# A change to a kernel

A Trainium2 kernel in raw Bass. Each change is traced through the code before it is run; then its result is given, and at the end why.

## The inputs

From the reference program:

~~~python
D_MODEL = 1024
BATCH = 1
SEQ = 1024
DEPTH = 2
DEC_BATCH = 1
DEC_SEQ = 256
PAST_LEN = 128
N_EVEN = (DEPTH + 1) // 2
N_ODD = DEPTH // 2
D_FF = 4 * D_MODEL
EPS = 1e-6
GDN_HEADS = 4
GDN_DK = 128
GDN_DV = 128
GDN_CONV = 5
GDN_CHUNK = 64
GDN_W = GDN_HEADS * GDN_DV
GDN_COLS = 4 * GDN_W + 4 * GDN_HEADS
RWKV_HEADS = 8
RWKV_N = 64
RWKV_W = RWKV_HEADS * RWKV_N
RWKV_DECAY_LORA = 64
RWKV_AAA_LORA = 64
RWKV_GATE_LORA = 128
RWKV_LN_EPS = 64e-5
RWKV_COLS = 3 * RWKV_W + 2 * RWKV_DECAY_LORA + 2 * RWKV_AAA_LORA + RWKV_GATE_LORA
P_EVEN = GDN_COLS + RWKV_COLS
MLA_HEADS = 8
MLA_Q_LORA = 256
MLA_KV_LORA = 128
MLA_NOPE = 128
MLA_ROPE = 64
MLA_V = 128
ROPE_BASE = 10000.0
Q_BLOCK = 128
P_ODD = MLA_Q_LORA + MLA_KV_LORA + MLA_ROPE
kernel_name = 'hybrid_gdn_rwkv7_mla_encoder'
~~~

The reference program's inputs, by name, type and shape:

~~~text
x_prompt: float32 [1, 1024, 1024]
x_sample: float32 [1, 256, 1024]
norm_mix_pre: float32 [2, 1024]
norm_mix_post: float32 [2, 1024]
norm_ffn_pre: float32 [2, 1024]
norm_ffn_post: float32 [2, 1024]
w_ff1: float32 [2, 1024, 4096]
w_ff2: float32 [2, 4096, 1024]
w_in_even: float32 [1, 1024, 3984]
w_out_even: float32 [1, 1024, 1024]
gdn_conv: float32 [1, 5, 1536]
gdn_A_log: float32 [1, 2, 4]
gdn_dt_bias: float32 [1, 2, 4]
gdn_o_norm: float32 [1, 128]
rwkv_mu: float32 [1, 2, 1920]
rwkv_w0: float32 [1, 2, 512]
rwkv_w2: float32 [1, 2, 64, 512]
rwkv_a0: float32 [1, 2, 512]
rwkv_a2: float32 [1, 2, 64, 512]
rwkv_g2: float32 [1, 128, 512]
rwkv_k_k: float32 [1, 512]
rwkv_k_a: float32 [1, 512]
rwkv_r_k: float32 [1, 8, 64]
rwkv_ln_g: float32 [1, 512]
rwkv_ln_b: float32 [1, 512]
w_in_odd: float32 [1, 1024, 448]
mla_q_norm: float32 [1, 256]
mla_w_q_b: float32 [1, 256, 1536]
mla_kv_norm: float32 [1, 128]
mla_w_kv_b: float32 [1, 128, 2048]
w_out_odd: float32 [1, 1024, 1024]
~~~

## The kernel

This version passes the check below. Parts that the changes do not touch are left out, as marked.

~~~python
import math
from contextlib import ExitStack
import numpy as np
import concourse.bass as bass
from concourse import mybir
F32 = mybir.dt.float32
F32R = mybir.dt.float32r
ACT = mybir.ActivationFunctionType
ALU = mybir.AluOpType
AX = mybir.AxisListType
P = 128
D = 1024
KB = D // P
T_PROMPT, T_SAMPLE = 1024, 256
NT = T_PROMPT + T_SAMPLE
TILES = NT // P
TILES_P = T_PROMPT // P
D_FF = 4 * D
EPS = 1e-6
GH, GD = 4, 128
GW = GH * GD
RH, RN = 8, 64
RW = RH * RN
# ... lines 24 to 32 left out
SPAN = T_PROMPT + PAD + T_SAMPLE
PIECES = ((0, 512), (512, 512), (1024, 256))
LEVELS = 7
MH, NOPE, ROPE, MV = 8, 128, 64, 128
Q_LORA, KV_LORA = 256, 128
NORM_WEIGHTS = ("norm_mix_pre", "norm_mix_post", "norm_ffn_pre", "norm_ffn_post")
# ... lines 39 to 42 left out
class Chain:
    def __init__(self, eng, sem, i=None, per=0, before=0):
        self.eng, self.sem, self.i, self.per, self.before, self.n = eng, sem, i, per, before, 0
# ... lines 46 to 49 left out
    def done(self):
        assert self.i is None or self.n == self.per, (self.sem, self.n, self.per)
class Env:
    def __init__(self, nc, stack, tag):
        self.nc, self.stack, self.tag, self.made = nc, stack, tag, []
    def sb(self, name, shape, dtype=F32):
        return self.stack.enter_context(self.nc.sbuf_tensor(f"{self.tag}_{name}", shape, dtype))
    def pair(self, name, shape):
        return [self.sb(f"{name}_{part}", shape, F32R) for part in ("high", "low")]
    def banks(self, n):
        return [self.stack.enter_context(self.nc.psum_tensor(f"{self.tag}_bank{i}", [P, 512], F32)) for i in range(n)]
    def sem(self, name):
        sem = self.sems.enter_context(self.nc.semaphore(f"{self.tag}_{name}"))
        self.made.append(sem)
        return sem
def token_tiles(prompt, sample):
    return tuple(v[0].rearrange("(t p) d -> p t d", p=P) for v in (prompt, sample))
def product(pe, out, stationary, moving, start, stop):
    pe.matmul(out, stationary[0], moving[0], start=start, stop=False)
    pe.matmul(out, stationary[0], moving[1], start=False, stop=False)
# ... lines 70 to 78 stand in the diff
    gpost, gpre = gain_ps[0], gain_ps[-1]
    eps = E.sb("eps", [P, 1])
    h = [E.sb(f"h{j}", [P, D]) for j in range(2)]
    squares = E.sb("squares", [P, D])
    sq1, rt1, rc1, sq2, rt2, rc2 = (E.sb(n, [P, TILES]) for n in ("sq1", "rt1", "rc1", "sq2", "rt2", "rc2"))
    ps = [E.stack.enter_context(nc.psum_tensor(f"{E.tag}_ps{j}", [P, KB, P], F32)) for j in range(2)]
    (gains, eps_set, mix_squares, mix_root, mix_inverse, mix_scaled, x_updated, x_squares, x_root, x_inverse, h_ready,
     turned, high_done, low_done) = (
        E.sem(n) for n in ("gains", "eps_set", "mix_squares", "mix_root", "mix_inverse", "mix_scaled", "x_updated",
# ... lines 88 to 93 stand in the diff
        return v[:, t:t + 1]
    def part(t):
        return slice(None), slice(None), slice(t * P, (t + 1) * P)
    with nc.Block() as block:
        @block.sync
        def _(sp):
            def load(t):
                dst = x_old[t % AHEAD][:, :] if mixed else X[:, t, :]
                sp.dma_start(dst, of(x_src, t)).then_inc(loaded[t % AHEAD], 16)
            load(0)
# ... lines 104 to 110 stand in the diff
                        load(t + AHEAD)
                    sp.dma_start(of(x_dst, t), X[:, t, :]).then_inc(stored, 16)
                sp.wait_ge(stored, 16 * TILES)
            else:
                for t in range(1, TILES):
                    if t >= AHEAD:
                        sp.wait_ge(loaded[t % AHEAD], 16 * (t // AHEAD))
                    load(t)
        @block.scalar
        def _(act):
            def mix_root_of(t):
                act.activation(squares[:, :], X[:, t, :], ACT.Square, accum_out=col(sq1, t)).then_inc(mix_squares, 1)
                act.wait_ge(mix_squares, t + 1)
                act.activation(col(rt1, t), col(sq1, t), ACT.Sqrt, bias=eps[:, :], scale=1.0 / D).then_inc(mix_root, 1)
            def x_root_of(t):
                if mixed:
# ... lines 127 to 133 stand in the diff
                act.wait_ge(turned, t + 1)
                act.activation(hT[0][part(t)], ps[t % 2][:, :, :], ACT.Copy).then_inc(high_done, 1)
            act.wait_ge(eps_set, 1)
            for t in range(-2, TILES):
                if mixed and t + 2 < TILES:
# ... lines 139 to 145 stand in the diff
            if mixed:
# ... lines 147 to 153 stand in the diff
                dve.wait_ge(mix_root, t + 1)
                dve.reciprocal(col(rc1, t), col(rt1, t)).then_inc(mix_inverse, 1)
                dve.wait_ge(mix_inverse, t + 1)
                dve.scalar_tensor_tensor(X[:, t, :], X[:, t, :], col(rc1, t), gpost[:, :], ALU.mult, ALU.mult).then_inc(mix_scaled, 1)
            def rows(t):
# ... lines 159 to 164 stand in the diff
            def low(t):
                dve.wait_ge(high_done, t + 1)
                dve.tensor_tensor(hT[1][part(t)], ps[t % 2][:, :, :], hT[0][part(t)].bitcast(F32), ALU.subtract).then_inc(low_done, 1)
            dve.memset(eps[:, :], EPS).then_inc(eps_set, 1)
            dve.wait_ge(gains, 1)
            for t in range(-2, TILES):
                if t == -1:
                    dve.wait_ge(gains, len(gain_in))
                if mixed and t + 2 < TILES:
# ... lines 174 to 181 stand in the diff
            for i, first in enumerate(gain_in):
                for k in range(KB):
# ... lines 184 to 190 stand in the diff
                        pe.wait_ge(low_done, t - 1)
                    for k in range(KB):
                        last = pe.transpose(ps[t % 2][:, k, :], h[t % 2][:, k * P:(k + 1) * P], ident[:, :])
                    last.then_inc(turned, 1)
def in_projections(nc, E, hT, w_in, gates, conv_w, mu, o_norm_w, conv_dst, shift_dst, z_dst):
    CONV, SHIFT = CONV_BLOCKS // 3, RWKV_BLOCKS // 3
    TURNS = CONV + SHIFT
# ... lines 198 to 204 left out
    mixed = [E.sb(f"mixed{j}", [P, SPAN]) for j in range(3)]
# ... lines 206 to 212 left out
    bank = E.banks(8)
    BANK = (0, 1, 2, 3, 4, 5, 6, 7, 2)
    w_loaded = [E.sem(f"w_loaded{j}") for j in range(3)]
    stored = [E.sem(f"stored{j}") for j in range(3)]
    z_stored = [E.sem(f"z_stored{j}") for j in range(2)]
    w_high, w_low, multiplied, copied, taps_done, silu_done, conv_chain, shift_chain, zeroed, taps_loaded, setup_chain = (
        E.sem(n) for n in ("w_high", "w_low", "multiplied", "copied", "taps_done", "silu_done", "conv_chain", "shift_chain",
                           "zeroed", "taps_loaded", "setup_chain"))
    z_loaded, o_norm_loaded, z_w_high, z_w_low, z_product, z_silu, z_done, ab_done = (
        E.sem(n) for n in ("z_loaded", "o_norm_loaded", "z_w_high", "z_w_low", "z_product", "z_silu", "z_done", "ab_done"))
    wv = w_in.rearrange("(k p) n -> p k n", p=P)
    CREDIT = 3
    with nc.Block() as block:
        @block.sync
        def _(sp):
            def load(j, col):
                sp.dma_start(w_raw[j][:, :, :], wv[:, :, col]).then_inc(w_loaded[j], 16)
# ... lines 230 to 303 left out
            def low(i):
                for j in range(3):
                    pool.wait_ge(w_high, 3 * i + j + 1)
                    pool.tensor_tensor(w[j][1][:, :, :], w_raw[j][:, :, :], w[j][0][:, :, :].bitcast(F32),
                                       ALU.subtract).then_inc(w_low, 1)
# ... lines 309 to 356 left out
        def _(dve):
# ... lines 358 to 387 left out
            with dve.Fori(0, SHIFT) as i:
                mix(i, i + CONV, shift_tap, 3, Chain(dve, shift_chain, i, 3 * 2))
            dve.wait_ge(o_norm_loaded, 16)
            for t in range(TILES):
                dve.wait_ge(z_silu, 2 * t + 2)
                dve.tensor_copy(gates[:, t, :], bank[2 * (t % 4) + 1][:, REST:H]).then_inc(ab_done, 1)
                zh = z[t % 2][:, :].rearrange("p (h n) -> p h n", n=GD)
# ... lines 395 to 425 stand in the diff
                sp.wait_ge(w2_low, i + 1)
# ... lines 427 to 473 stand in the diff
                high(UP - 1)
# ... lines 475 to 524 stand in the diff
    qkv = two("qkv", [P, CONV_BLOCKS, P])
    rk = two("rk", [P, RWKV_BLOCKS, P])
    squares = two("squares", [P, 3 * GH, P])
    root = two("root", [NORMS, P])
    fb = two("fb", [P, 3, GH, P])
    fd = [two(f"fd{d}", [P, 2, RB, P]) for d in range(2)]
    tb = two("tb", [P, 5, GW])
# ... lines 532 to 534 left out
        two(n, [P, RB, P]) for n in ("kk_raw", "k_a_part", "k_rest", "r_weighed", "rksum"))
# ... lines 536 to 538 left out
    w2, a2, g2 = (E.sb(n, [P, RW]) for n in ("w2", "a2", "g2"))
# ... lines 540 to 546 left out
    bank = E.banks(8)
# ... lines 548 to 873 left out
def mix_scopes(nc, phase, dram, ins, acc, gates, ident, conv_fm, shift_fm, z_tm, stop):
# ... lines 875 to 878 left out
    with ExitStack() as own:
        def sb(name, shape):
            return own.enter_context(nc.sbuf_tensor(name, shape, F32))
        eps = sb("eps", [P, 1])
# ... lines 883 to 896 left out
    AHEAD = 3
# ... lines 898 to 902 left out
    X = [Xp[quad[g]][:, slot[g], :, :] for g in range(G)]
# ... lines 904 to 941 left out
    ps = E.stack.enter_context(nc.psum_tensor(f"{E.tag}_ps", [P, 8, 512], F32))
# ... lines 943 to 983 left out
    def mixed_halves(pair, m, first, h=None):
        n, rows = 1 << m, pair[:, :, :, :]
# ... lines 986 to 993 left out
        rows = pair[:, :, :, :]
# ... lines 995 to 997 left out
        rows = ident[:, :]
# ... lines 999 to 1094 left out
            def turn(i, n, d, src):
                if n > 0:
                    pe.wait_ge(s["turned_out"], 4 * i + n)
                for k in range(RB):
                    last = pe.transpose(ps[:, 0, k * P:(k + 1) * P], src[d][:, k, :], ident[:, :])
                last.then_inc(s["turned"], 1)
# ... lines 1101 to 1703 left out
    ps = [E.stack.enter_context(nc.psum_tensor(f"{E.tag}_ps{j}", [P, 2, 512], F32)) for j in range(4)]
    params, eps_set, centred, squared, summed, rooted, inverse, dve_chain, act_chain, pool_chain, used_g, used_r = (
        E.sem(n) for n in ("params", "eps_set", "centred", "squared", "summed", "rooted", "inverse", "dve_chain",
                           "act_chain", "pool_chain", "used_g", "used_r"))
    w_high, w_low, turned, high_done, low_done, multiplied, done = (
        E.sem(n) for n in ("w_high", "w_low", "turned", "high_done", "low_done", "multiplied", "done"))
    loaded = [E.sem(f"loaded{j}") for j in range(2)]
# ... lines 1711 to 1720 left out
            def load(t):
                j = t % 2
                sp.dma_start(z[j][:, :], z_tm[t]).then_inc(loaded[j], 16)
                sp.dma_start(gb[j][:, :, :].rearrange("p a n -> p (a n)"), tm_both[t][:, 3 * GW:5 * GW]).then_inc(loaded[j], 16)
# ... lines 1725 to 1737 left out
            def turn(t):
                pe.wait_ge(used_r, t + 1)
                pe.wait_ge(used_g, t + 1)
                if t >= 2:
                    pe.wait_ge(low_done, t - 1)
                for k in range(KB):
                    last = pe.transpose(ps[t % 2][:, k // 4, (k % 4) * P:(k % 4 + 1) * P], mix[:, t, k * P:(k + 1) * P], ident[:, :])
                last.then_inc(turned, 1)
# ... lines 1746 to 1800 left out
        def _(pool):
            link = Chain(pool, pool_chain)
            def scale(t):
                j, og = t % 2, heads_g(t)
                pool.wait_ge(inverse, t + 1)
                pool.wait_ge(loaded[j], 32 * (t // 2) + 32)
                link(pool.tensor_tensor(og, og, bc(stat[j][:, 0:GH], GD), ALU.mult))
                pool.tensor_tensor(og, og, z[j][:, :].rearrange("p (h n) -> p h n", n=GD), ALU.mult).then_inc(used_g, 1)
            for t in range(TILES):
                scale(t)
            pool.wait_ge(used_g, TILES)
# ... lines 1812 to 1838 left out
            def low(t):
                dve.wait_ge(high_done, t + 1)
                dve.tensor_tensor(halves(mT[t % 2][1]), ps[t % 2][:, :, :], halves(mT[t % 2][0]).bitcast(F32),
                                  ALU.subtract).then_inc(low_done, 1)
# ... lines 1843 to 1880 left out
    eps = E.sb("eps", [P, 1])
    g = E.sb("g", [P, 3])
    row_root = E.sb("row_root", [P, TILES])
    bank = E.banks(8)
# ... lines 1885 to 1887 left out
     terms, turned, kr_high, kr_done, zeroed) = (
        E.sem(n) for n in ("ones_loaded", "tables_loaded", "gains_loaded", "weights_loaded", "eps_set", "w_high", "w_low",
                           "swap_high", "swap_low", "multiplied", "squared", "q_high", "q_low", "raw_out", "sums", "rooted",
                           "row_rooted", "row_inverse", "row_done", "inverse", "normal", "kv_high", "kv_low", "terms",
                           "turned", "kr_high", "kr_done", "zeroed"))
# ... lines 1893 to 1896 left out
        t0, n = PIECES[q]
        return bank[4 * (q % 2) + b][:, 0:n]
    def piece(q):
        t0, n = PIECES[q]
# ... lines 1901 to 1993 left out
        def _(pool):
            pool.memset(krB[ROPE:P, :].bitcast(F32), 0.0).then_inc(zeroed, 1)
            pool.wait_ge(zeroed, 1)
# ... lines 1997 to 2030 left out
            def low(q):
                dve.wait_ge(kv_high, q + 1)
                dve.tensor_tensor(kvl[1][:, piece(q)], kvlT[:, piece(q)], kvl[0][:, piece(q)].bitcast(F32),
                                  ALU.subtract).then_inc(kv_low, 1)
# ... lines 2035 to 2072 left out
def attend(nc, E, ins, ident, ql, kvl, kvlT, krA, krB, tables, row_scale, raw_weights, out):
# ... lines 2074 to 2076 left out
    GROUP = 2
    GROUPS = ALL // GROUP
# ... lines 2079 to 2090 left out
    ps = E.stack.enter_context(nc.psum_tensor(f"{E.tag}_ps", [P, 8, 512], F32))
    SCORES, TURN, OUT, SIDE = (0, 2), 4, 6, 7
    loaded = [E.sem(f"loaded{j}") for j in range(2)]
    (rows_turned, rows_high, rows_low, w_flipped, w_flipped_out, wa_product, wa_high, wa_low, wrope_high, wrope_low,
     qa_product, qa_high, qa_low, qr_product, qr_terms, qr_turned, qr_high, qr_low) = (
        E.sem(n) for n in ("rows_turned", "rows_high", "rows_low", "w_flipped", "w_flipped_out", "wa_product", "wa_high",
                           "wa_low", "wrope_high", "wrope_low", "qa_product", "qa_high", "qa_low", "qr_product", "qr_terms",
                           "qr_turned", "qr_high", "qr_low"))
    scored, largest, shifted, exped, inverse, scaled, turned, high_done, low_done, weighted, written = (
        E.sem(n) for n in ("scored", "largest", "shifted", "exped", "inverse", "scaled", "turned", "high_done", "low_done",
                           "weighted", "written"))
# ... lines 2102 to 2126 left out
        def _(sp):
            for g in range(2, MH):
                sp.wait_ge(w_flipped, g - 1)
                sp.wait_ge(wrope_low, g - 1)
                load_head_weights(sp, ins, raw_weights, g, loaded[g % 2])
# ... lines 2132 to 2202 left out
            def turn(n):
                pe.wait_ge(scaled, n + 1)
                if n >= 1:
                    pe.wait_ge(low_done, n)
                else:
                    pe.wait_ge(qa_low, NQ)
                to = turned_keys(n)
                for b in range(keys(n)[1] // P):
                    last = pe.transpose(to[:, b, :], w_sm[n % (LAG + 1)][:, b * P:(b + 1) * P], ident[:, :])
                last.then_inc(turned, 1)
# ... lines 2213 to 2394 left out
            def low(n):
                dve.wait_ge(high_done, n + 1)
                dve.tensor_tensor(weights(n, 1), turned_keys(n), weights(n, 0).bitcast(F32), ALU.subtract).then_inc(low_done, 1)
# ... lines 2398 to 2430 left out
def latent_tensors(nc, stack, spare):
    def pair(name, shape):
        return [stack.enter_context(nc.sbuf_tensor(f"{name}_{part}", shape, F32R)) for part in ("high", "low")]
    def one(name, shape, dtype=F32):
        return stack.enter_context(nc.sbuf_tensor(name, shape, dtype))
    raw_weights = [[one(f"{name}{j}", shape) for j in range(2)]
                   for name, shape in (("wq", [P, 2, NOPE]), ("wk", [P, NOPE]), ("wr", [P, 2, 2, ROPE]))]
# ... lines 2438 to 2465 stand in the diff
            for u in range(2):
                for i in range(4):
                    last = pe.transpose(ps[2][:, u, i * P:(i + 1) * P], wv[:, 4 * u + i, :], ident[:, :])
                last.then_inc(flipped, 1)
            for h in range(MH):
                if h % 4 == 0:
                    pe.wait_ge(flipped_out, h // 4 + 1)
                if h % PER == 0:
                    pe.wait_ge(w_loaded[h // PER], 16)
                if h >= 2:
                    pe.wait_ge(w_low, h - 1)
                for half in range(2):
                    last = pe.matmul(ps[h % 2][:, half, :], wvT[:, h, :], w_raw[:, h, half * 512:(half + 1) * 512],
                                     start=True, stop=True)
                last.then_inc(w_product, 1)
# ... lines 2481 to 2487 stand in the diff
                            pe.wait_ge(w_low, h + 1)
                        last = product(pe, ps[2 + t % 2][:, half, :], both(mT[t % 2], slice(None), slice(h * P, (h + 1) * P)),
                                       both(w, slice(None), h, slice(half * 512, (half + 1) * 512)), h == 0, h == MH - 1)
                last.then_inc(multiplied, 1)
        @block.scalar
        def _(act):
            def high(t):
# ... lines 2495 to 2500 stand in the diff
                act.wait_ge(flipped, u + 1)
                act.activation(wvT[:, 4 * u:4 * u + 4, :].rearrange("p b n -> p (b n)"), ps[2][:, u, :], ACT.Copy).then_inc(flipped_out, 1)
# ... lines 2503 to 2527 stand in the diff
        def _(sp):
            for sem in sems:
                sp.sem_clear(sem)
def program(nc, ins, outs, stop=99):
    scratch = {}
    def dram(name, shape):
        scratch[name] = nc.dram_tensor(f"s_{name}", shape, F32, kind="Internal").ap()
        return scratch[name]
    with ExitStack() as whole:
        def scope(tag):
            stack = ExitStack()
            E = Env(nc, stack, tag)
            E.sems = whole
            return stack, E
        _, top = scope("top")
        top.stack = whole
        gates = top.sb("gates", [P, TILES, 4 * GH])
        ident = top.sb("ident", [P, P])
        gain_rows = top.sb("gain_rows", [2 * KB * len(NORM_WEIGHTS), P])
        def gain(name, layer):
            return KB * (2 * NORM_WEIGHTS.index(name) + layer)
# ... lines 2549 to 2551 left out
            def _(sp):
                sp.dma_start(ident[:, :], ins["c_ident"]).then_inc(ident_loaded, 16)
                for i, name in enumerate(NORM_WEIGHTS):
                    sp.dma_start(gain_rows[2 * KB * i:2 * KB * (i + 1), :], ins[name].rearrange("l (k n) -> (l k) n", n=P)
                                 ).then_inc(ident_loaded, 16)
                sp.wait_ge(ident_loaded, 16 * (1 + len(NORM_WEIGHTS)))
# ... lines 2558 to 2560 left out
        def phase(tag, f, *args, **kw):
            stack, E = scope(tag)
            with stack:
                E.sems = stack
                f(nc, E, *args, **kw)
                clear_semaphores(nc, E.made)
        x_in = token_tiles(ins["x_prompt"], ins["x_sample"])
        x_tm = dram("x", [TILES, P, D]).rearrange("t p d -> p t d")
        x_mid = (x_tm[:, 0:TILES_P, :], x_tm[:, TILES_P:TILES, :])
        x_out = token_tiles(*outs)
        def pair(stack, name):
            return [stack.enter_context(nc.sbuf_tensor(f"{name}_{part}", [P, KB, NT], F32R)) for part in ("high", "low")]
        with ExitStack() as wide:
            hT = pair(wide, "hT_first")
# ... lines 2575 to 2578 left out
            phase("project", in_projections, hT, w_in, gates, ins["gdn_conv"][0], ins["rwkv_mu"][0], ins["gdn_o_norm"][0],
                  conv_fm, shift_fm, z_tm)
        acc = top.sb("acc", [P, TILES, D])
        if stop > 1:
            mix_scopes(nc, phase, dram, ins, acc, gates, ident, conv_fm, shift_fm, z_tm, stop)
# ... lines 2584 to 2592 stand in the diff
            latent = latent_tensors(nc, own, acc)
            with ExitStack() as wide:
                hT = pair(wide, "hT_attention")
# ... lines 2596 to 2608 stand in the diff
    s = np.arange(P)[:, None]
    t = np.arange(P)[None, :]
    mid = P // 2
    c = {"c_ident": np.eye(P), "c_ones": np.ones((P, P))}
    block = np.arange(3 * GH)[None, :, None]
    of = np.where(block < 2 * GH, block, 2 * GH + 2 * (block - 2 * GH) + s[:, :, None] // RN)
# ... lines 2615 to 2641 left out
def kernel(**inputs):
# ... lines 2643 to 2645 left out
    arrays, ins = {}, {}
    for name, a in {**inputs, **constants()}.items():
        a = np.ascontiguousarray(a)
        arrays[f"in_{name}"] = a
        ins[name] = nc.dram_tensor(f"in_{name}", a.shape, F32, kind="ExternalInput").ap()
# ... lines 2651 to 2654 left out
~~~

## The check

Each version is built for the chip and then run in the instruction-level simulator with its race detector on. The run must end, and the outputs must be finite and agree with the reference within bounds. A version can fail by a data race, a semaphore race, a deadlock, NaN or inf, wrong values, a read of memory that it has not written, or a refusal by the build. The simulator fills memory that was never written with NaN and refuses most reads of bytes that still belong to an earlier tile.

## Change 1, to the kernel above

~~~diff
--- before.py
+++ after.py
@@ -70,9 +70,11 @@
     return pe.matmul(out, stationary[1], moving[0], start=False, stop=stop)
 def both(pair, *index):
     return tuple(part[index] for part in pair)
-def residual_norm(nc, E, x_src, x_dst, hT, ident, gain_rows, X, g_post, g_pre):
+def residual_norm(nc, E, x_src, x_dst, hT, ident, gain_rows, X, g_post, g_pre, up=None):
     mixed, pre = g_post is not None, g_pre is not None
-    AHEAD = 3
+    rows_only = pre and hT is None
+    AHEAD = 5 if rows_only else 3
+    BEHIND = 2
     x_old = [E.sb(f"x_old{j}", [P, D]) for j in range(AHEAD)]
     gain_in = [g for g in (g_post, g_pre) if g is not None]
     gain_ps = [E.stack.enter_context(nc.psum_tensor(f"{E.tag}_gain{i}", [P, D], F32)) for i in range(len(gain_in))]
@@ -88,6 +90,9 @@
                            "x_squares", "x_root", "x_inverse", "h_ready", "turned", "high_done", "low_done"))
     loaded = [E.sem(f"loaded{j}") for j in range(AHEAD)]
     stored = E.sem("stored")
+    slot_stored = [E.sem(f"slot_stored{j}") for j in range(AHEAD)]
+    def x_new(t):
+        return x_old[t % AHEAD][:, :] if rows_only else X[:, t, :]
     def of(views, t):
         return views[0][:, t, :] if t < TILES_P else views[1][:, t - TILES_P, :]
     def col(v, t):
@@ -104,7 +109,21 @@
             if mixed:
                 for t in range(1, AHEAD):
                     load(t)
-            if mixed:
+            if up is not None:
+                sp.dma_start(up.w1_raw[:, :, :], up.w1v[:, :, 0:up.n]).then_inc(up.w1_loaded, 16)
+                sp.dma_start(up.w2_raw[:, :, :], up.w2v[:, 0:up.n // P, :]).then_inc(up.w2_loaded, 16)
+            if rows_only:
+                for t in range(TILES):
+                    sp.wait_ge(x_updated, t + 1)
+                    sp.dma_start(of(x_dst, t), x_new(t)).then_inc(slot_stored[t % AHEAD], 16)
+                    n = t - BEHIND
+                    if n >= 0 and n + AHEAD < TILES:
+                        sp.wait_ge(slot_stored[n % AHEAD], 16 * (n // AHEAD) + 16)
+                        sp.wait_ge(h_ready, n + 1)
+                        load(n + AHEAD)
+                for j in range(AHEAD):
+                    sp.wait_ge(slot_stored[j], 16 * len(range(j, TILES, AHEAD)))
+            elif mixed:
                 for t in range(TILES):
                     sp.wait_ge(x_updated, t + 1)
                     if t + AHEAD < TILES:
@@ -127,7 +146,7 @@
                     act.wait_ge(x_updated, t + 1)
                 else:
                     act.wait_ge(loaded[t % AHEAD], 16 * (t // AHEAD) + 16)
-                act.activation(squares[:, :], X[:, t, :], ACT.Square, accum_out=col(sq2, t)).then_inc(x_squares, 1)
+                act.activation(squares[:, :], x_new(t), ACT.Square, accum_out=col(sq2, t)).then_inc(x_squares, 1)
                 act.wait_ge(x_squares, t + 1)
                 act.activation(col(rt2, t), col(sq2, t), ACT.Sqrt, bias=eps[:, :], scale=1.0 / D).then_inc(x_root, 1)
             def high(t):
@@ -139,7 +158,7 @@
                     mix_root_of(t + 2)
                 if pre and 0 <= t + 1 < TILES:
                     x_root_of(t + 1)
-                if pre and t >= 0:
+                if hT is not None and t >= 0:
                     high(t)
         @block.gpsimd
         def _(pool):
@@ -147,7 +166,7 @@
                 for t in range(TILES):
                     pool.wait_ge(loaded[t % AHEAD], 16 * (t // AHEAD) + 16)
                     pool.wait_ge(mix_scaled, t + 1)
-                    pool.tensor_tensor(X[:, t, :], X[:, t, :], x_old[t % AHEAD][:, :], ALU.add).then_inc(x_updated, 1)
+                    pool.tensor_tensor(x_new(t), X[:, t, :], x_old[t % AHEAD][:, :], ALU.add).then_inc(x_updated, 1)
         @block.vector
         def _(dve):
             def mixer(t):
@@ -159,6 +178,9 @@
                 dve.wait_ge(x_root, t + 1)
                 dve.reciprocal(col(rc2, t), col(rt2, t)).then_inc(x_inverse, 1)
                 dve.wait_ge(x_inverse, t + 1)
+                if rows_only:
+                    dve.scalar_tensor_tensor(X[:, t, :], x_new(t), col(rc2, t), gpre[:, :], ALU.mult, ALU.mult).then_inc(h_ready, 1)
+                    return
                 if t >= 2:
                     dve.wait_ge(turned, t - 1)
                 dve.scalar_tensor_tensor(h[t % 2][:, :], X[:, t, :], col(rc2, t), gpre[:, :], ALU.mult, ALU.mult).then_inc(h_ready, 1)
@@ -174,8 +196,10 @@
                     mixer(t + 2)
                 if pre and 0 <= t + 1 < TILES:
                     rows(t + 1)
-                if pre and t >= 0:
+                if hT is not None and t >= 0:
                     low(t)
+            if pre and hT is None:
+                dve.wait_ge(h_ready, TILES)
         @block.tensor
         def _(pe):
             n_rows = gain_rows.shape[0]
@@ -184,7 +208,7 @@
                     row = ident[0:n_rows, first + k:first + k + 1].broadcast_to([n_rows, P])
                     last = pe.matmul(gain_ps[i][:, k * P:(k + 1) * P], row, gain_rows[:, :], start=True, stop=True)
                 last.then_inc(gains, 1)
-            if pre:
+            if hT is not None:
                 for t in range(TILES):
                     pe.wait_ge(h_ready, t + 1)
                     if t >= 2:
@@ -395,31 +419,44 @@
                 dve.tensor_tensor(zh, zh, bcm(o_norm[:, :], GH), ALU.mult).then_inc(z_done, 1)
             dve.wait_ge(ab_done, TILES)
             dve.wait_ge(z_done, TILES)
-def feed_forward(nc, E, hT, acc, w1, w2):
+class FirstWeights:
+    def __init__(self, E, w1, w2):
+        self.n = n = 2 * P
+        self.w1v = w1.rearrange("(k p) n -> p k n", p=P)
+        self.w2v = w2.rearrange("(b p) n -> p b n", p=P)
+        self.w1_raw = E.sb("w1_raw", [P, KB, n])
+        self.w2_raw = E.sb("w2_raw", [P, n // P, D])
+        self.w1_loaded, self.w2_loaded = E.sem("w1_loaded"), E.sem("w2_loaded")
+def feed_forward(nc, E, rows, ident, hT, acc, up):
     GB = 2
     GROUPS = D_FF // (GB * P)
     NQ = len(PIECES)
-    w1_raw = E.sb("w1_raw", [P, KB, GB * P])
-    w2_raw = E.sb("w2_raw", [P, GB, D])
+    w1_raw, w2_raw, w1v, w2v = up.w1_raw, up.w2_raw, up.w1v, up.w2v
+    w1_loaded, w2_loaded = up.w1_loaded, up.w2_loaded
+    E.made += [w1_loaded, w2_loaded]
     w1_sb = E.pair("w1", [P, KB, GB * P])
     w2_sb = E.pair("w2", [P, GB, D])
     f = E.pair("f", [P, GB, NT])
     relu = [E.sb(f"relu{j}", [P, 512]) for j in range(2)]
     square = [E.sb(f"square{j}", [P, 512]) for j in range(2)]
-    bank = E.banks(8)
-    w1_loaded, w2_loaded, w1_high, w1_low, w2_high, w2_low, up_product, relu_done, squared, f_high, f_low, down_product, added, zeroed = (
-        E.sem(n) for n in ("w1_loaded", "w2_loaded", "w1_high", "w1_low", "w2_high", "w2_low", "up_product", "relu_done",
-                           "squared", "f_high", "f_low", "down_product", "added", "zeroed"))
-    w1v = w1.rearrange("(k p) n -> p k n", p=P)
-    w2v = w2.rearrange("(b p) n -> p b n", p=P)
+    bank = E.banks(4)
+    down = [E.stack.enter_context(nc.psum_tensor(f"{E.tag}_down{j}", [P, 2, 512], F32)) for j in range(2)]
+    w1_high, w1_low, w2_high, w2_low, up_product, relu_done, squared, f_high, f_low, down_product, added = (
+        E.sem(n) for n in ("w1_high", "w1_low", "w2_high", "w2_low", "up_product", "relu_done",
+                           "squared", "f_high", "f_low", "down_product", "added"))
+    turned, row_high, row_low = (E.sem(n) for n in ("turned", "row_high", "row_low"))
     UP = GB * NQ
     DOWN = TILES * 2
     UNITS = [(q, b) for q in range(NQ) for b in range(GB)]
+    BEFORE_FIRST = 4
+    TURNS = ((4, 5), (6, 7), (8, 9))
+    def out_of(u):
+        return down[(u % 4) // 2][:, u % 2, :]
+    def part(t):
+        return slice(None), slice(None), slice(t * P, (t + 1) * P)
     with nc.Block() as block:
         @block.sync
         def _(sp):
-            sp.dma_start(w1_raw[:, :, :], w1v[:, :, 0:GB * P]).then_inc(w1_loaded, 16)
-            sp.dma_start(w2_raw[:, :, :], w2v[:, 0:GB, :]).then_inc(w2_loaded, 16)
             with sp.Fori(0, GROUPS - 1) as i:
                 sp.wait_ge(w1_low, i + 1)
                 sp.dma_start(w1_raw[:, :, :], w1v[:, :, bass.ds((i + 1) * (GB * P), GB * P)]).then_inc(w1_loaded, 16)
@@ -427,47 +464,64 @@
                 sp.dma_start(w2_raw[:, :, :], w2v[:, bass.ds((i + 1) * GB, GB), :]).then_inc(w2_loaded, 16)
         @block.tensor
         def _(pe):
-            with pe.Fori(0, GROUPS) as i:
+            def turn(t):
+                if t >= 2:
+                    pe.wait_ge(row_low, t - 1)
+                for k in range(KB):
+                    last = pe.transpose(down[t % 2][:, k // 4, (k % 4) * P:(k % 4 + 1) * P], rows[:, t, k * P:(k + 1) * P], ident[:, :])
+                last.then_inc(turned, 1)
+            def group(i, first):
                 pe.wait_ge(w1_low, i + 1)
                 for u, (q, b) in enumerate(UNITS):
                     t0, n = PIECES[q]
-                    pe.wait_ge(relu_done, UP * i + u + 1)
+                    pe.wait_ge(relu_done, UP * i + (u + 1))
+                    if first:
+                        pe.wait_ge(row_low, (t0 + n) // P)
                     for k in range(KB):
                         last = product(pe, bank[u % 4][:, 0:n], both(w1_sb, slice(None), k, slice(b * P, (b + 1) * P)),
                                        both(hT, slice(None), k, slice(t0, t0 + n)), k == 0, k == KB - 1)
+                        if first and k == 1 and u < len(TURNS):
+                            for t in TURNS[u]:
+                                turn(t)
                     last.then_inc(up_product, 1)
                 pe.wait_ge(w2_low, i + 1)
                 for t in range(TILES):
                     if t % 4 == 0:
-                        pe.wait_ge(f_low, UP * i + GB * (t // 4 + 1) + 2)
+                        pe.wait_ge(f_low, UP * i + (GB * (t // 4 + 1) + 2))
                     for half in range(2):
                         u = 2 * t + half
-                        pe.wait_ge(added, DOWN * i + u + 1)
+                        pe.wait_ge(added, DOWN * i + (u + 1))
                         for b in range(GB):
-                            last = product(pe, bank[4 + u % 4][:, :], both(f, slice(None), b, slice(t * P, (t + 1) * P)),
+                            last = product(pe, out_of(u), both(f, slice(None), b, slice(t * P, (t + 1) * P)),
                                            both(w2_sb, slice(None), b, slice(half * 512, (half + 1) * 512)),
                                            b == 0, b == GB - 1)
                         last.then_inc(down_product, 1)
+            for t in range(BEFORE_FIRST):
+                turn(t)
+            group(0, True)
+            with pe.Fori(0, GROUPS - 1) as i:
+                group(i + 1, False)
         @block.scalar
         def _(act):
-            act.sem_inc(relu_done, 4)
-            act.sem_inc(squared, 2)
-            act.sem_inc(f_low, 2)
-            act.wait_ge(w1_loaded, 16)
-            act.activation(w1_sb[0][:, :, :], w1_raw[:, :, :], ACT.Copy).then_inc(w1_high, 1)
-            def group(i, more):
+            def row(t):
+                act.wait_ge(turned, t + 1)
+                act.activation(hT[0][part(t)], down[t % 2][:, :, :].rearrange("p a (k n) -> p (a k) n", n=P), ACT.Copy).then_inc(row_high, 1)
+            def group(i, first, more):
                 def high(u):
                     q, b = UNITS[u]
                     t0, n = PIECES[q]
-                    act.wait_ge(squared, UP * i + u + 1 + 2)
+                    act.wait_ge(squared, UP * i + (u + 1 + 2))
                     act.activation(f[0][:, b, t0:t0 + n], square[u % 2][:, 0:n], ACT.Copy).then_inc(f_high, 1)
                 act.wait_ge(w2_loaded, 16 * i + 16)
                 act.wait_ge(added, DOWN * i + 4)
                 act.activation(w2_sb[0][:, :, :], w2_raw[:, :, :], ACT.Copy).then_inc(w2_high, 1)
                 for u, (q, b) in enumerate(UNITS):
                     n = PIECES[q][1]
-                    act.wait_ge(up_product, UP * i + u + 1)
-                    act.wait_ge(squared, UP * i + u + 1)
+                    if first and u < len(TURNS):
+                        for t in TURNS[u]:
+                            row(t)
+                    act.wait_ge(up_product, UP * i + (u + 1))
+                    act.wait_ge(squared, UP * i + (u + 1))
                     act.activation(relu[u % 2][:, 0:n], bank[u % 4][:, 0:n], ACT.Relu).then_inc(relu_done, 1)
                     if u > 0:
                         high(u - 1)
@@ -475,50 +529,67 @@
                 if more:
                     act.wait_ge(w1_loaded, 16 * i + 32)
                     act.activation(w1_sb[0][:, :, :], w1_raw[:, :, :], ACT.Copy).then_inc(w1_high, 1)
-            with act.Fori(0, GROUPS - 1) as i:
-                group(i, True)
-            group(GROUPS - 1, False)
+            act.sem_inc(relu_done, 4)
+            act.sem_inc(squared, 2)
+            act.sem_inc(f_low, 2)
+            act.wait_ge(w1_loaded, 16)
+            act.activation(w1_sb[0][:, :, :], w1_raw[:, :, :], ACT.Copy).then_inc(w1_high, 1)
+            for t in range(BEFORE_FIRST):
+                row(t)
+            group(0, True, True)
+            with act.Fori(0, GROUPS - 2) as i:
+                group(i + 1, False, True)
+            group(GROUPS - 1, False, False)
         @block.gpsimd
         def _(pool):
-            def w2_split(i):
+            def split(i):
+                pool.wait_ge(w1_high, i + 1)
+                pool.tensor_tensor(w1_sb[1][:, :, :], w1_raw[:, :, :], w1_sb[0][:, :, :].bitcast(F32),
+                                   ALU.subtract).then_inc(w1_low, 1)
                 pool.wait_ge(w2_high, i + 1)
                 pool.tensor_tensor(w2_sb[1][:, :, :], w2_raw[:, :, :], w2_sb[0][:, :, :].bitcast(F32),
                                    ALU.subtract).then_inc(w2_low, 1)
-            pool.memset(acc[:, :, :], 0.0).then_inc(zeroed, 1)
-            w2_split(0)
-            with pool.Fori(0, GROUPS - 1) as i:
-                pool.wait_ge(w1_high, i + 2)
-                pool.tensor_tensor(w1_sb[1][:, :, :], w1_raw[:, :, :], w1_sb[0][:, :, :].bitcast(F32),
-                                   ALU.subtract).then_inc(w1_low, 1)
-                w2_split(i + 1)
+            with pool.Fori(0, GROUPS) as i:
+                split(i)
         @block.vector
         def _(dve):
-            dve.sem_inc(added, 4)
-            dve.wait_ge(w1_high, 1)
-            dve.tensor_tensor(w1_sb[1][:, :, :], w1_raw[:, :, :], w1_sb[0][:, :, :].bitcast(F32),
-                              ALU.subtract).then_inc(w1_low, 1)
-            dve.wait_ge(zeroed, 1)
-            with dve.Fori(0, GROUPS) as i:
+            def row(t):
+                dve.wait_ge(row_high, t + 1)
+                dve.tensor_tensor(hT[1][part(t)], down[t % 2][:, :, :].rearrange("p a (k n) -> p (a k) n", n=P),
+                                  hT[0][part(t)].bitcast(F32), ALU.subtract).then_inc(row_low, 1)
+            def group(i, first):
                 def low(u):
                     q, b = UNITS[u]
                     t0, n = PIECES[q]
-                    dve.wait_ge(f_high, UP * i + u + 1)
+                    dve.wait_ge(f_high, UP * i + (u + 1))
                     dve.tensor_tensor(f[1][:, b, t0:t0 + n], square[u % 2][:, 0:n], f[0][:, b, t0:t0 + n].bitcast(F32),
                                       ALU.subtract).then_inc(f_low, 1)
                 for u, (q, b) in enumerate(UNITS):
                     n = PIECES[q][1]
-                    dve.wait_ge(relu_done, UP * i + u + 1 + 4)
-                    dve.wait_ge(f_low, UP * i + u + 1)
+                    if first and u < len(TURNS):
+                        for t in TURNS[u]:
+                            row(t)
+                    dve.wait_ge(relu_done, UP * i + (u + 1 + 4))
+                    dve.wait_ge(f_low, UP * i + (u + 1))
                     dve.tensor_tensor(square[u % 2][:, 0:n], relu[u % 2][:, 0:n], relu[u % 2][:, 0:n],
                                       ALU.mult).then_inc(squared, 1)
                     if u > 0:
                         low(u - 1)
                 low(UP - 1)
                 for u in range(DOWN):
-                    dve.wait_ge(down_product, DOWN * i + u + 1)
+                    dve.wait_ge(down_product, DOWN * i + (u + 1))
                     a = acc[:, u // 2, (u % 2) * 512:(u % 2 + 1) * 512]
-                    dve.tensor_tensor(a, a, bank[4 + u % 4][:, :], ALU.add).then_inc(added, 1)
-                dve.wait_ge(added, DOWN * i + DOWN + 4)
+                    if first:
+                        dve.tensor_copy(a, out_of(u)).then_inc(added, 1)
+                    else:
+                        dve.tensor_tensor(a, a, out_of(u), ALU.add).then_inc(added, 1)
+                dve.wait_ge(added, DOWN * i + (DOWN + 4))
+            dve.sem_inc(added, 4)
+            for t in range(BEFORE_FIRST):
+                row(t)
+            group(0, True)
+            with dve.Fori(0, GROUPS - 1) as i:
+                group(i + 1, False)
 def prepare_tokens(nc, E, ins, ident, eps, gates, rates, conv_fm, shift_fm, fm_both, fm_dir, tm_both, tm_dir):
     def two(name, shape):
         return [E.sb(f"{name}_{j}", shape) for j in range(2)]
@@ -2438,28 +2509,59 @@
     kvlT = spare[:, :, :].rearrange("p t d -> p (t d)")[:, 4096:4096 + NT]
     return (pair("ql", [P, 2, NT]), pair("kvl", [P, NT]), kvlT, one("krA", [P, NT], F32R), one("krB", [P, NT], F32R),
             one("rope_tables", [P, NT]), one("row_scale", [P, TILES]), raw_weights)
-def project_latent(nc, E, ins, ident, mix, w_out):
+def project_latent(nc, E, ins, ident, mix, w_out, x, g_post, g_pre, up):
     CHUNKS = 4
     PER = KB // CHUNKS
+    RING = 3
     w_raw = E.sb("w_raw", [P, KB, D])
     w = E.pair("w", [P, KB, D])
     wv, wvT = E.sb("wv", [P, MH, MV]), E.sb("wvT", [P, MH, KV_LORA])
     mT = [E.pair(f"mT{j}", [P, D]) for j in range(2)]
+    x_row = [E.sb(f"x_row{j}", [P, D]) for j in range(RING)]
+    squares = E.sb("squares", [P, D])
+    gpost, gpre, eps = E.sb("gpost", [P, D]), E.sb("gpre", [P, D]), E.sb("eps", [P, 1])
+    sq1, rt1, rc1, sq2, rt2, rc2 = (E.sb(n, [P, TILES]) for n in ("sq1", "rt1", "rc1", "sq2", "rt2", "rc2"))
     ps = [E.stack.enter_context(nc.psum_tensor(f"{E.tag}_ps{j}", [P, 2, 512], F32)) for j in range(4)]
     w_loaded = [E.sem(f"w_loaded{c}") for c in range(CHUNKS)]
-    wv_loaded, flipped, flipped_out, w_product, w_high, w_low, high_done, low_done, multiplied, done = (
+    loaded = [E.sem(f"loaded{j}") for j in range(RING)]
+    stored = [E.sem(f"stored{j}") for j in range(RING)]
+    wv_loaded, flipped, flipped_out, w_product, w_high, w_low, high_done, low_done, multiplied = (
         E.sem(n) for n in ("wv_loaded", "flipped", "flipped_out", "w_product", "w_high", "w_low", "high_done", "low_done",
-                           "multiplied", "done"))
+                           "multiplied"))
+    gains, eps_set, mix_squares, mix_root, mix_inverse, mix_scaled, x_updated, x_squares, x_root, x_inverse, h_ready = (
+        E.sem(n) for n in ("gains", "eps_set", "mix_squares", "mix_root", "mix_inverse", "mix_scaled", "x_updated",
+                           "x_squares", "x_root", "x_inverse", "h_ready"))
     def two(ap):
         return ap.rearrange("p (a n) -> p a n", a=2)
+    def x_of(t):
+        return x[0][:, t, :] if t < TILES_P else x[1][:, t - TILES_P, :]
+    def col(v, t):
+        return v[:, t:t + 1]
     with nc.Block() as block:
         @block.sync
         def _(sp):
+            def load(t):
+                sp.dma_start(x_row[t % RING][:, :], x_of(t)).then_inc(loaded[t % RING], 16)
             sp.dma_start(wv[:, :, :], ins["mla_w_kv_b"][0].rearrange("p (h n) -> p h n", n=NOPE + MV)[:, :, NOPE:NOPE + MV]
                          ).then_inc(wv_loaded, 16)
             for c in range(CHUNKS):
                 sp.dma_start(w_raw[:, c * PER:(c + 1) * PER, :],
                              w_out.rearrange("(k p) n -> p k n", p=P)[:, c * PER:(c + 1) * PER, :]).then_inc(w_loaded[c], 16)
+            sp.dma_start(gpost[:, :], g_post.partition_broadcast(P)).then_inc(gains, 16)
+            sp.dma_start(gpre[:, :], g_pre.partition_broadcast(P)).then_inc(gains, 16)
+            for t in range(RING):
+                load(t)
+            sp.dma_start(up.w1_raw[:, :, :], up.w1v[:, :, 0:up.n]).then_inc(up.w1_loaded, 16)
+            sp.dma_start(up.w2_raw[:, :, :], up.w2v[:, 0:up.n // P, :]).then_inc(up.w2_loaded, 16)
+            for t in range(TILES):
+                sp.wait_ge(x_updated, t + 1)
+                sp.dma_start(x_of(t), x_row[t % RING][:, :]).then_inc(stored[t % RING], 16)
+                if t >= 1 and t + RING - 1 < TILES:
+                    sp.wait_ge(stored[(t - 1) % RING], 16 * ((t - 1) // RING) + 16)
+                    sp.wait_ge(h_ready, t)
+                    load(t + RING - 1)
+            for j in range(RING):
+                sp.wait_ge(stored[j], 16 * len(range(j, TILES, RING)))
         @block.tensor
         def _(pe):
             pe.wait_ge(wv_loaded, 16)
@@ -2481,7 +2583,7 @@
             for t in range(TILES):
                 pe.wait_ge(low_done, t + 1)
                 if t >= 2:
-                    pe.wait_ge(done, t - 1)
+                    pe.wait_ge(mix_scaled, t - 1)
                 for half in range(2):
                     for h in range(MH):
                         if t + half == 0:
@@ -2495,6 +2597,16 @@
                 if t >= 2:
                     act.wait_ge(multiplied, t - 1)
                 act.activation(mT[t % 2][0][:, :], mix[:, t, :], ACT.Copy).then_inc(high_done, 1)
+            def mix_root_of(t):
+                act.wait_ge(multiplied, t + 1)
+                act.activation(two(squares[:, :]), ps[2 + t % 2][:, :, :], ACT.Square, accum_out=col(sq1, t)).then_inc(mix_squares, 1)
+                act.wait_ge(mix_squares, t + 1)
+                act.activation(col(rt1, t), col(sq1, t), ACT.Sqrt, bias=eps[:, :], scale=1.0 / D).then_inc(mix_root, 1)
+            def x_root_of(t):
+                act.wait_ge(x_updated, t + 1)
+                act.activation(squares[:, :], x_row[t % RING][:, :], ACT.Square, accum_out=col(sq2, t)).then_inc(x_squares, 1)
+                act.wait_ge(x_squares, t + 1)
+                act.activation(col(rt2, t), col(sq2, t), ACT.Sqrt, bias=eps[:, :], scale=1.0 / D).then_inc(x_root, 1)
             high(0)
             high(1)
             for u in range(2):
@@ -2503,25 +2615,48 @@
             for h in range(MH):
                 act.wait_ge(w_product, h + 1)
                 act.activation(two(w[0][:, h, :]), ps[h % 2][:, :, :], ACT.Copy).then_inc(w_high, 1)
+            act.wait_ge(eps_set, 1)
             for t in range(TILES):
-                act.wait_ge(multiplied, t + 1)
-                act.activation(two(mix[:, t, :]), ps[2 + t % 2][:, :, :], ACT.Copy).then_inc(done, 1)
+                mix_root_of(t)
                 if t + 2 < TILES:
                     high(t + 2)
-            act.wait_ge(done, TILES)
+                x_root_of(t)
+        @block.gpsimd
+        def _(pool):
+            for t in range(TILES):
+                pool.wait_ge(loaded[t % RING], 16 * (t // RING) + 16)
+                pool.wait_ge(mix_scaled, t + 1)
+                pool.tensor_tensor(x_row[t % RING][:, :], mix[:, t, :], x_row[t % RING][:, :], ALU.add).then_inc(x_updated, 1)
         @block.vector
         def _(dve):
             def low(t):
                 dve.wait_ge(high_done, t + 1)
                 dve.tensor_tensor(mT[t % 2][1][:, :], mix[:, t, :], mT[t % 2][0][:, :].bitcast(F32), ALU.subtract).then_inc(low_done, 1)
+            def mixer(t):
+                dve.wait_ge(mix_root, t + 1)
+                dve.reciprocal(col(rc1, t), col(rt1, t)).then_inc(mix_inverse, 1)
+                dve.wait_ge(mix_inverse, t + 1)
+                dve.scalar_tensor_tensor(two(mix[:, t, :]), ps[2 + t % 2][:, :, :], col(rc1, t), two(gpost[:, :]),
+                                         ALU.mult, ALU.mult).then_inc(mix_scaled, 1)
+            def rows(t):
+                dve.wait_ge(x_root, t + 1)
+                dve.reciprocal(col(rc2, t), col(rt2, t)).then_inc(x_inverse, 1)
+                dve.wait_ge(x_inverse, t + 1)
+                dve.scalar_tensor_tensor(mix[:, t, :], x_row[t % RING][:, :], col(rc2, t), gpre[:, :],
+                                         ALU.mult, ALU.mult).then_inc(h_ready, 1)
+            dve.memset(eps[:, :], EPS).then_inc(eps_set, 1)
             low(0)
             low(1)
             for h in range(MH):
                 dve.wait_ge(w_high, h + 1)
                 dve.tensor_tensor(two(w[1][:, h, :]), ps[h % 2][:, :, :], two(w[0][:, h, :]).bitcast(F32), ALU.subtract).then_inc(w_low, 1)
-            for t in range(2, TILES):
-                low(t)
-            dve.wait_ge(low_done, TILES)
+            dve.wait_ge(gains, 32)
+            for t in range(TILES):
+                mixer(t)
+                if t + 2 < TILES:
+                    low(t + 2)
+                rows(t)
+            dve.wait_ge(h_ready, TILES)
 def clear_semaphores(nc, sems):
     with nc.Block() as block:
         @block.sync
@@ -2584,9 +2719,12 @@
         if stop <= 4:
             return scratch
         with ExitStack() as wide:
+            _, first = scope("up0")
+            first.stack = first.sems = wide
+            up = FirstWeights(first, ins["w_ff1"][0], ins["w_ff2"][0])
+            phase("norm1", residual_norm, x_in, x_mid, None, ident, gain_rows, acc, gain("norm_mix_post", 0), gain("norm_ffn_pre", 0), up)
             hT = pair(wide, "hT_ffn0")
-            phase("norm1", residual_norm, x_in, x_mid, hT, ident, gain_rows, acc, gain("norm_mix_post", 0), gain("norm_ffn_pre", 0))
-            phase("ffn0", feed_forward, hT, acc, ins["w_ff1"][0], ins["w_ff2"][0])
+            phase("ffn0", feed_forward, acc, ident, hT, acc, up)
         if stop == 5:
             return scratch
         with ExitStack() as own:
@@ -2596,13 +2734,15 @@
                 phase("norm2", residual_norm, x_mid, x_mid, hT, ident, gain_rows, acc, gain("norm_ffn_post", 0), gain("norm_mix_pre", 1))
                 phase("latent", latents, ins, hT, acc, *latent)
             phase("attend", attend, ins, ident, *latent, acc)
-        phase("out1", project_latent, ins, ident, acc, ins["w_out_odd"][0])
-        if stop <= 6:
-            return scratch
         with ExitStack() as wide:
+            _, first = scope("up1")
+            first.stack = first.sems = wide
+            up = FirstWeights(first, ins["w_ff1"][1], ins["w_ff2"][1])
+            phase("out1", project_latent, ins, ident, acc, ins["w_out_odd"][0], x_mid, ins["norm_mix_post"][1], ins["norm_ffn_pre"][1], up)
+            if stop <= 6:
+                return scratch
             hT = pair(wide, "hT_ffn1")
-            phase("norm3", residual_norm, x_mid, x_mid, hT, ident, gain_rows, acc, gain("norm_mix_post", 1), gain("norm_ffn_pre", 1))
-            phase("ffn1", feed_forward, hT, acc, ins["w_ff1"][1], ins["w_ff2"][1])
+            phase("ffn1", feed_forward, acc, ident, hT, acc, up)
         phase("norm4", residual_norm, x_mid, x_out, None, ident, gain_rows, acc, gain("norm_ffn_post", 1), None)
     return scratch
 def constants():
~~~

### Trace

1. Hunks in order.
- `residual_norm`: adds `up`, `rows_only`, AHEAD 5 for `x_old`, `slot_stored`, `x_new(t)`.
- Its sync block: loads `up.w1_raw` and `up.w2_raw`, and has a new store/load ring.
- Its act, pool, dve and pe blocks: X[:, t] now receives the normed rows; turning is gated by `hT is not None`.
- `FirstWeights`: raw weights and two semaphores that outlive a phase.
- `feed_forward`: `bank` shrinks to 4, `down` is 2 x [P,2,512]; ten row turns move in; group 0 is peeled; the `acc` memset is replaced by `tensor_copy`; the whole split moves to pool.
- `project_latent`: takes over norm3, with a 3-slot `x_row`, `gpost`/`gpre` by DMA, and a new pool block.
- `program`: new scopes; hT is allocated after norm1 and out1.

2. Space in out1, bytes per partition. Gates 640, ident 512, gain_rows 512, acc 40960: 42624. Up 16384, w_raw 32768, w pair 65536, wv and wvT 8192, mT 16384, x_row 12288, squares 4096, gains 8192: 206464. Eps and six [P,10] columns add under 500. Against about 208 KiB about 6 KB remains. ffn: 42624 + 16384 + hT 81920 + w1/w2 pairs 32768 + f 20480 + relu/square 8192 = 202368, which fits. PSUM: ffn 4 + 4 banks, out1 4 x 2, norm1 4 + 4; each is exactly eight.

3. norm1 ring. Loads 0 to 4 fill the slots. At t=2, n=0: waits `slot_stored[0]` 16 and `h_ready` 1, then load(5) into slot 0. Last: t=6, n=4, load(9). Readers of slot n: the pool add (in place, behind x_updated), act's Square, dve's `rows`, and the store. `h_ready` n+1 follows x_root, which follows the Square, so every reader is closed. Pool's second wait on a slot, 32, can only be met by that later load. Final counts are 2 per slot, matching `len(range(j, TILES, AHEAD))`.

4. Could norm1 lock? load(n+5) needs x_updated n+3 and h_ready n+1. `rows(n)` follows `mixer(n+1)`, which reads only X, with no load. x_updated n+3 needs at most load n+2. No cycle. norm4 has pre False, so `rows_only` is False and its old branch runs; norm0 and norm2 have hT.

5. X[:, t] in norm1: dve writes it in `mixer`, pool reads it, then `rows` overwrites it. `rows` waits x_root, after x_updated t+1, so pool's read is complete. `rows` takes one PSUM tensor, `gpre`, and two SBUF operands, of which one is the scalar column. `dve.wait_ge(h_ready, TILES)` covers the last write.

6. Weights crossing phases: `w1_loaded` gets +16 in norm1 or out1. Does that phase's clear race it? The semaphores are in `first.made`, not in that phase's list; `E.made += [w1_loaded, w2_loaded]` clears them only after ffn. Act waits 16, then `16 * i + 32` up to i=14, so 256, which is 16 loads: one early and fifteen from `sp.Fori(0, GROUPS - 1)`. w2's last wait is 16*15+16 = 256. Consistent.

7. Turns in ffn. PE turns 0 to 3; turn(2) waits row_low 1 and turn(3) row_low 2, so each `down` pair is reused only after dve's read, itself after act's through row_high. u=0 waits row_low (0+512)/128 = 4, then after k=1 turn(4) needs 3 and turn(5) needs 4. u=1: turn(6) needs 5, turn(7) needs 6. u=2 waits 8, met by turns through 7; then 8 and 9. u=4 waits 10. hT is therefore written before every read.

8. Do the mid-unit turns deadlock? Act at u=0 does row(4), row(5) before `up_product` 1, and PE issues those turns before finishing u=0. Dve does rows 4 and 5, then waits relu_done 5. At u=1 act does rows 6 and 7, then up_product 2, relu(1), high(0) needing squared 3, from dve's square(0), which precedes dve's row(6). Dve then squares(1) and low(0). Act's row(8) follows high(0), and PE's u=2 needs row_low 8 only. No cycle; u=3 onward is the ordinary pipeline.

9. Does a transpose inside an open accumulation damage it? The Trainium skill's PSUM page limits the clearing of written bits to the output's bank and quadrants. Transposes go to `down`, the open sum to `bank[u % 4]`: separate banks, as is needed against collisions as well.

10. Down part: `out_of(u)` cycles four banks. u waits added u+1 with a seed of 4, so bank u is reused after add u-4. u=0 in group 0 overwrites a turning bank after row_low 10. `acc` holds the source rows; dve's first `tensor_copy` into it follows its own row(9), hence turned 10, so PE has read them all. The copy writes all 20 halves, replacing the memset; later groups add.

11. Splits: act emits w1_high(0), w2_high(0), w1_high(1), and so on; pool consumes in that order. Act overwrites w1 after the sixth up_product, and w2 after added 20*i+4. Groups run 0, 1 to 14, 15 on act, and 0 plus 1 to 15 on pe and dve. Final increments of row_low, w2_low, f_low and added are all waited for.

12. out1: `mixer(t)` reads ps[2+t%2] after act's Square (mix_root), and PE reuses it after mix_scaled t-1. `mixer` overwrites mix[:, t] after multiplied t+1, beyond both high(t) and low(t). Ring: t=1 waits stored[0] 16, h_ready 1, load(3); last t=7 loads 9. Store counts are 4, 3, 3. Dve does mixer(t), low(t+2), rows(t); high(t+2) comes from act before x_root(t). PE t+2 needs low_done t+3 and mix_scaled t+1. No cycle.

13. `squares` is reused by both Squares on act, each followed by its semaphore wait, so the write is complete. The removed waits on `done` and `low_done` lose nothing: act is the last waiter on multiplied, PE on low_done, pool on mix_scaled, sp on x_updated, dve on h_ready.

14. New operand forms: Square over [P,2,512] with one accumulator column. The Trainium skill says results are added along the free dim, so one sum of 1024 per partition is expected. `partition_broadcast(P)` on a [1024] row is a repeated DMA source, which is allowed. How the builder takes these two is not shown in the printed lines.

15. No fault was found in the printed lines. The riskiest access is the turn into `down` while unit sums are open and `acc` is both source and destination; `pe.wait_ge(row_low, t - 1)` and row(9) ahead of the copies close it. The forecast is a pass, with the remaining doubt on the two operand forms.

Verdict before the run: it passes the check (chance of passing: 83 in 100).

### Result

The version passed the check. It also gave the right result on a Trainium2 chip.

## Why change 1 passed

A near version failed with a semaphore race:

~~~text
SemaphoreRace: DVE (I-8025) waits for semaphore $179 norm1_stored >= 16, which can be met by SP (I-7877) (incremented it to 16) and also by SP (I-7880) (incremented it to 32): on hardware the wait may pass after either.
~~~

From that version to this one:

~~~diff
--- before.py
+++ after.py
@@ -73,5 +73,7 @@
 def residual_norm(nc, E, x_src, x_dst, hT, ident, gain_rows, X, g_post, g_pre, up=None):
     mixed, pre = g_post is not None, g_pre is not None
-    AHEAD = 3
+    rows_only = pre and hT is None
+    AHEAD = 5 if rows_only else 3
+    BEHIND = 2
     x_old = [E.sb(f"x_old{j}", [P, D]) for j in range(AHEAD)]
     gain_in = [g for g in (g_post, g_pre) if g is not None]
@@ -89,4 +91,7 @@
     loaded = [E.sem(f"loaded{j}") for j in range(AHEAD)]
     stored = E.sem("stored")
+    slot_stored = [E.sem(f"slot_stored{j}") for j in range(AHEAD)]
+    def x_new(t):
+        return x_old[t % AHEAD][:, :] if rows_only else X[:, t, :]
     def of(views, t):
         return views[0][:, t, :] if t < TILES_P else views[1][:, t - TILES_P, :]
@@ -108,5 +113,16 @@
                 sp.dma_start(up.w1_raw[:, :, :], up.w1v[:, :, 0:up.n]).then_inc(up.w1_loaded, 16)
                 sp.dma_start(up.w2_raw[:, :, :], up.w2v[:, 0:up.n // P, :]).then_inc(up.w2_loaded, 16)
-            if mixed:
+            if rows_only:
+                for t in range(TILES):
+                    sp.wait_ge(x_updated, t + 1)
+                    sp.dma_start(of(x_dst, t), x_new(t)).then_inc(slot_stored[t % AHEAD], 16)
+                    n = t - BEHIND
+                    if n >= 0 and n + AHEAD < TILES:
+                        sp.wait_ge(slot_stored[n % AHEAD], 16 * (n // AHEAD) + 16)
+                        sp.wait_ge(h_ready, n + 1)
+                        load(n + AHEAD)
+                for j in range(AHEAD):
+                    sp.wait_ge(slot_stored[j], 16 * len(range(j, TILES, AHEAD)))
+            elif mixed:
                 for t in range(TILES):
                     sp.wait_ge(x_updated, t + 1)
@@ -131,5 +147,5 @@
                 else:
                     act.wait_ge(loaded[t % AHEAD], 16 * (t // AHEAD) + 16)
-                act.activation(squares[:, :], X[:, t, :], ACT.Square, accum_out=col(sq2, t)).then_inc(x_squares, 1)
+                act.activation(squares[:, :], x_new(t), ACT.Square, accum_out=col(sq2, t)).then_inc(x_squares, 1)
                 act.wait_ge(x_squares, t + 1)
                 act.activation(col(rt2, t), col(sq2, t), ACT.Sqrt, bias=eps[:, :], scale=1.0 / D).then_inc(x_root, 1)
@@ -151,5 +167,5 @@
                     pool.wait_ge(loaded[t % AHEAD], 16 * (t // AHEAD) + 16)
                     pool.wait_ge(mix_scaled, t + 1)
-                    pool.tensor_tensor(X[:, t, :], X[:, t, :], x_old[t % AHEAD][:, :], ALU.add).then_inc(x_updated, 1)
+                    pool.tensor_tensor(x_new(t), X[:, t, :], x_old[t % AHEAD][:, :], ALU.add).then_inc(x_updated, 1)
         @block.vector
         def _(dve):
@@ -163,7 +179,6 @@
                 dve.reciprocal(col(rc2, t), col(rt2, t)).then_inc(x_inverse, 1)
                 dve.wait_ge(x_inverse, t + 1)
-                if hT is None:
-                    dve.wait_ge(stored, 16 * (t + 1))
-                    dve.scalar_tensor_tensor(X[:, t, :], X[:, t, :], col(rc2, t), gpre[:, :], ALU.mult, ALU.mult).then_inc(h_ready, 1)
+                if rows_only:
+                    dve.scalar_tensor_tensor(X[:, t, :], x_new(t), col(rc2, t), gpre[:, :], ALU.mult, ALU.mult).then_inc(h_ready, 1)
                     return
                 if t >= 2:
~~~

The easiest place to break is norm1, where `rows` now writes the normed row over `X[:, t, :]` while the residual row must still go to DRAM. In the near version the store read X, so dve guarded the overwrite with `dve.wait_ge(stored, 16 * (t + 1))`. SP waits `x_updated` before each store but does not wait for the store before it to land, and all of them count on one `stored`. The message says the wait for 16 can be met by the increment to 16 or the one to 32.

The Trainium skill's DMA page gives the rule: when two DMAs in flight share a semaphore, partial completions can fill the count before the earlier one is done. On a chip the overwrite could then precede the end of the first store's read (not run).

Here `x_new(t)` puts the sum in `x_old[t % AHEAD]`. Pool writes it, act and dve read it, and the store takes it from there. Nothing stores X, so dve needs no store wait. Slot reuse is guarded by `sp.wait_ge(slot_stored[n % AHEAD], 16 * (n // AHEAD) + 16)` and `h_ready`. The second store of a slot needs a load issued after that wait, so each slot semaphore has one store in flight. In the kernel before the change, `rows` wrote `h`, and only the full total, `16 * TILES`, was awaited on `stored`.

The trace in hindsight. The forecast was right. Steps 3 and 5 carry it: the slot ring, and the overwrite of X behind `x_root`. Neither says that two stores on one semaphore is the danger, nor that moving the sum out of X removes the need for dve to wait on a store. Step 4 is false in "reads only X": `mixer` also reads `col(rc1, t)` and `gpost`, and waits on `mix_root`; its no-load conclusion holds. Step 8 is false in "needs row_low 8 only": PE at u=2 also waits `relu_done` 3, met by the seed of 4, and its turns 8 and 9 wait `row_low` 7 and 8. Step 14 rested on unseen builder behaviour; the result settles that both operand forms are accepted.

To carry over. When a buffer is to be overwritten after an outgoing DMA, check whether the waited semaphore can have a second DMA in flight; one semaphore per slot, with the slot's next DMA issued only after that wait, keeps the count unambiguous.
